# A change to a kernel

A Trainium2 kernel in Tile. Each change is traced through the code before it is run; then its result is given, and at the end why.

## The inputs

From the reference program:

~~~python
D_MODEL = 1024
BATCH = 1
SEQ = 1024
DEPTH = 2
DEC_BATCH = 1
DEC_SEQ = 64
PAST_LEN = 512
CHUNK = 64
CONV_WIDTH = 4
EPS = 1e-6
D_LRU = 512
LRU_BLOCKS = 8
LRU_BLOCK_DIM = D_LRU // LRU_BLOCKS
LRU_C = 8.0
N_ATT_HEADS = 8
N_KV_HEADS = 2
ATT_HEAD_DIM = 64
D_ATT = N_ATT_HEADS * ATT_HEAD_DIM
D_KV = N_KV_HEADS * ATT_HEAD_DIM
N_IDX_HEADS = 4
IDX_DIM = 64
TOPK_MAX = 256
Q_BLOCK = 64
NUM_BUCKETS = 32
MAX_DISTANCE = 128
SSD_HEADS = 16
SSD_HEAD_DIM = 64
D_SSD = SSD_HEADS * SSD_HEAD_DIM
SSD_GROUPS = 2
D_STATE = 128
SSD_CONV_DIM = D_SSD + 2 * SSD_GROUPS * D_STATE
SSD_CHUNK = 64
D_MIX = D_LRU + D_ATT + D_SSD
SPLITS = (D_LRU, D_LRU, D_ATT, D_KV, D_KV, D_ATT, N_IDX_HEADS * IDX_DIM, IDX_DIM, N_IDX_HEADS, D_SSD, SSD_CONV_DIM, SSD_HEADS)
D_IN_PROJ = 2 * D_LRU + 2 * D_ATT + 2 * D_KV + N_IDX_HEADS * IDX_DIM + IDX_DIM + N_IDX_HEADS + D_SSD + SSD_CONV_DIM + SSD_HEADS
kernel_name = 'hymba_lru_dsa_ssd_streaming_step'
~~~

The reference program's inputs, by name, type and shape:

~~~text
x_prompt: float32 [1, 1024, 1024]
x_sample: float32 [1, 64, 1024]
cache_att_k: float32 [2, 1, 512, 2, 64]
cache_att_v: float32 [2, 1, 512, 2, 64]
cache_idx_k: float32 [2, 1, 512, 64]
state_lru_conv: float32 [2, 1, 3, 512]
state_lru_h: float32 [2, 1, 512]
state_ssd_conv: float32 [2, 1, 3, 1536]
state_ssd_h: float32 [2, 1, 16, 64, 128]
norm_w: float32 [2, 1024]
w_in: float32 [2, 1024, 5204]
lru_conv_w: float32 [2, 4, 512]
lru_conv_b: float32 [2, 512]
lru_w_a: float32 [2, 8, 64, 64]
lru_b_a: float32 [2, 512]
lru_w_x: float32 [2, 8, 64, 64]
lru_b_x: float32 [2, 512]
lru_lambda: float32 [2, 512]
att_q_norm: float32 [2, 64]
att_k_norm: float32 [2, 64]
rel_bias: float32 [32, 8]
ssd_conv_w: float32 [2, 4, 1536]
ssd_conv_b: float32 [2, 1536]
ssd_dt_bias: float32 [2, 16]
ssd_a_log: float32 [2, 16]
ssd_d: float32 [2, 16]
ssd_norm: float32 [2, 1024]
w_out: float32 [2, 2048, 1024]
~~~

## The kernel

This version passes the check below. Parts that the changes do not touch are left out, as marked.

~~~python
import numpy as np
from contextlib import ExitStack, contextmanager
import concourse.bass as bass
import concourse.tile as tile
import concourse.bacc as _bacc
from concourse import mybir
from concourse.bass_utils import run_bass_kernel_spmd as _run
from concourse._compat import with_exitstack
F32 = mybir.dt.float32
F32R = mybir.dt.float32r
BF = mybir.dt.bfloat16
I32 = mybir.dt.int32
AF = mybir.ActivationFunctionType
OP = mybir.AluOpType
AX = mybir.AxisListType.X
PSUM = bass.MemoryType.PSUM
DRAM = bass.MemoryType.DRAM
DEPTH = 2
PLAN = ('k0 v0', 'x8 z2 x10 x0 q0 x1 x2 z3 x3 q1 x9 x11 x4 q2 x5 x6 q3 x7',
        's0 z4 s0 s0 a0 s0 z5 s0 s0 a1 s0 z6 s0 s0 a2 s0 z7 s0 s0 a3',
        's1 l0 s1 s1 g0 s1 l1 s1 s1 g1 s1 l2 s1 s1 g2 s1 l3 s1 s1 g3', '')
RATE = 1.95
RAW = 2
U1 = 1
HG = ((0, 2, 4, 5, 6), (3, 5, 7))
KV = 1
YV = (0, 2, 3, 6)
YL = (1, 5, 7)
LATE = 100
AHEAD = 100
LEAD = 200
RB = 2
G2 = 5
IZ = (1, 0, 1, 1, 1, 0, 0)
LENG = (lambda v, g: v, lambda v, g: v)
DM = 1024
TP = 1024
TS = 64
T = TP + TS
PAST = 512
NT = 9
PW = T + 3
RW = T + 6
EIN = 5204
EPS = 1e-6
KTOP = 256
KTOP_S = (PAST + TS) // 4
BIG = float(2.0 ** 100)
FILL = -3.0e38
CH = ((0, 384), (384, 768), (768, T))
O_XL, O_GL, O_Q, O_K, O_V, O_GA, O_QI, O_KI, O_Z, O_XBC, O_DT = (
    0, 512, 1024, 1536, 1664, 1792, 2304, 2560, 2628, 3652, 5188)
BUCKET_FROM = (0, 1, 2, 3, 4, 5, 6, 7, 8, 12, 16, 23, 32, 46, 64, 91)
BLOCKS = [O_KI] + [o + 128 * i for o, n in ((O_QI, 2), (O_XL, 4), (O_GL, 4), (O_Q, 4), (O_K, 1), (O_V, 1), (O_GA, 4),
                                            (O_Z, 8), (O_XBC, 12)) for i in range(n)]
P_DT, P_A, P_D, P_QK, P_ALL = 160, 176, 192, 200, 328
def bucket_table():
    t = np.zeros((32, 384), np.float32)
    for m in range(384):
        rel = m - 255
        n = abs(rel)
        b = max(i for i in range(16) if BUCKET_FROM[i] <= n) + (16 if rel > 0 else 0)
        t[b, m] -= 1.0
        t[15, m] += 1.0
    return t
def rows_of(t):
    return 128 if t < 8 else TS
def pieces(a, b):
    out = []
    if a < TP:
        out.append((a, min(b, TP), a))
    if b > TP:
        s = max(a, TP)
        out.append((s, b, s + 3))
    return out
@with_exitstack
def body(ctx, tc, I, O):
    nc = tc.nc
    V, G, S, PE, SP = nc.vector, nc.gpsimd, nc.scalar, nc.tensor, nc.sync
    def dram(x, off, ap):
        return bass.AP(tensor=x.tensor, offset=x.offset + off, ap=ap)
    def pool(stack, name, **kw):
        kw.setdefault("bufs", 1)
        if kw.get("space") != DRAM:
            kw.setdefault("reuse_waits", "tile")
        return stack.enter_context(tc.tile_pool(name=name, **kw))
    @contextmanager
    def later(n):
        at = tc.cur_priority
        tc.cur_priority = at + n
        yield
        tc.cur_priority = at
# ... lines 93 to 98 left out
    def bank(tag, bufs):
        return psum.tile([128, 512], F32, name=tag, bufs=bufs)
    def mm_bank():
        return bank("mm", 3)
    def tp_bank():
        return bank("tp", 2)
    def s1_bank():
        return bank("s1", 1)
    def s2_bank():
        return bank("s2", 2)
    it = const.tile([128, 128], I32, name="it")
    G.iota(it, pattern=[[1, 128]], base=0, channel_multiplier=-1)
    identr = const.tile([128, 128], F32R, name="identr")
    V.tensor_scalar(identr, it, 0.0, None, op0=OP.is_equal)
    ident = identr.bitcast(F32)
    triu = const.tile([128, 128], F32, name="triu")
    V.tensor_scalar(triu, it, 0.0, None, op0=OP.is_ge)
    ones = const.tile([128, 128], F32, name="ones")
# ... lines 117 to 119 left out
    kb = const.tile([128, 7], F32, name="kb")
    ka = const.tile([128, 7], F32, name="ka")
    kn = const.tile([128, 7], F32, name="kn")
# ... lines 123 to 126 left out
    biasd = drp.tile([8, 128, 384], F32, name="biasd")
    def spread_bias(p):
        tab = p.tile([32, 384], F32, name="tab")
        SP.dma_start(tab, I["bucket_table"])
        rb = p.tile([32, 8], F32, name="rb")
        SP.dma_start(rb, I["rel_bias"])
        bp = s2_bank()
        PE.matmul(bp[:8, :384], rb, tab, start=True, stop=True)
        bv = lay.tile([128, 384], F32, name="g2", bufs=G2)[:8]
        S.activation(bv, bp[:8, :384], AF.Copy)
        SP.dma_start(biasd, bv[:, None, :].to_broadcast([8, 128, 384]))
    def rsqrt(ss, n, scale, tag, rows=128):
        x = small.tile([128, n], F32, name="rs_x" + tag)
        y = small.tile([128, n], F32, name="rs_y" + tag)
        t = small.tile([128, n], F32, name="rs_t" + tag)
        sh = small.tile([128, n], I32, name="rs_s" + tag)
        x, y, t, sh = x[:rows], y[:rows], t[:rows], sh[:rows]
        V.tensor_scalar(x, ss, scale, EPS, op0=OP.mult, op1=OP.add)
        V.tensor_scalar(sh, x.bitcast(I32), 1, None, op0=OP.logical_shift_right)
        V.tensor_scalar(y.bitcast(I32), sh, -1, 0x5f3759df, op0=OP.mult, op1=OP.add)
# ... lines 147 to 151 left out
    def softplus(out, x, n, tag, sign=1.0, where=None):
        e = (where or small).tile([128, n], F32, name="sp_e" + tag, bufs=1)
        z = (where or small).tile([128, n], F32, name="sp_z" + tag, bufs=1)
        z2 = (where or small).tile([128, n], F32, name="sp_z2" + tag, bufs=1)
        q = (where or small).tile([128, n], F32, name="sp_q" + tag, bufs=1)
        S.activation(e, x, AF.Abs)
        S.activation(e, e, AF.Exp, scale=-1.0)
        V.tensor_scalar(z, e, 2.0, None, op0=OP.add)
        V.reciprocal(z, z)
        V.tensor_tensor(z, z, e, op=OP.mult)
        V.tensor_tensor(z2, z, z, op=OP.mult)
        V.tensor_scalar(q, z2, 1.0 / 17, None, op0=OP.mult)
        for i in range(7, 0, -1):
            V.scalar_tensor_tensor(q, q, 1.0 / (2 * i + 1), z2, op0=OP.add, op1=OP.mult)
        V.scalar_tensor_tensor(q, q, 1.0, z, op0=OP.add, op1=OP.mult)
        V.tensor_scalar(z, x, sign, 0.0, op0=OP.mult, op1=OP.max)
        V.scalar_tensor_tensor(out, q, 2.0, z, op0=OP.mult, op1=OP.add)
    def load(block):
        raw = wts.tile([128, 1024], F32, name="wraw", bufs=RB)
        SP.dma_start(raw, block)
        return raw
    def split(raw, eng):
        hi = wts.tile([128, 1024], F32R, name="whi")
        lo = wts.tile([128, 1024], F32R, name="wlo")
        S.activation(hi, raw, AF.Copy)
        eng.tensor_tensor(lo, raw, hi.bitcast(F32), op=OP.subtract)
        return hi.rearrange("p (k c) -> p k c", k=8), lo.rearrange("p (k c) -> p k c", k=8)
    def weights(block, eng=G):
        with tc.high_priority(offset=AHEAD):
            return split(load(block), eng)
    streams = pool(ctx, "streams", side="right")
    def stream(k):
        out = []
        for q in "hl":
            t0 = streams.tile([128, 768], F32R, name=f"st{q}{k}a")
            t1 = streams.tile([128, T - 768], F32R, name=f"st{q}{k}b")
            out.append((t0[:, 0:384], t0[:, 384:768], t1))
        return out
    def three(ps, ws, xs, ci, c0=0):
        hi, lo = ws
        for k, (xh, xl) in enumerate(xs):
            PE.matmul(ps, hi[:, k, :], xh[ci][:, c0:], start=k == 0, stop=False)
            PE.matmul(ps, hi[:, k, :], xl[ci][:, c0:], start=False, stop=False)
            PE.matmul(ps, lo[:, k, :], xh[ci][:, c0:], start=False, stop=k == len(xs) - 1)
    def steps(gen, n=None):
        for _ in gen:
            if n is not None:
                n -= 1
                if n == 0:
                    return
    xd = [drp.tile([128, T], F32, name=f"xd{d}") for d in range(8)]
    X = {}
    stX = ExitStack()
    xpool = pool(stX, "X")
    pk = [lay.tile([128, P_ALL], F32, name=f"pk{l}") for l in range(DEPTH)]
    def load_x(ci):
        a, b = CH[ci]
        for d in range(8):
            X[d, ci] = xpool.tile([128, b - a], F32, name=f"X{d}_{ci}")
            SP.dma_start(X[d, ci], I["x_t"][128 * d:128 * d + 128, a:b])
    def first_sums(ci):
        a, b = CH[ci]
        acc = xpool.tile([128, 384], F32, name="xacc", bufs=2)[:, :b - a]
        for d in range(8):
            sq = xpool.tile([128, 384], F32, name="xsq", bufs=4)[:, :b - a]
            S.activation(sq if d else acc, X[d, ci], AF.Square)
            if d:
                V.tensor_tensor(acc, acc, sq, op=OP.add)
        return token_sums(acc, ci)
    def spread(r, t0, dst):
        dg = lay.tile([128, 384], F32, name="dg")
        for t in range(t0, t0 + 3):
            n = rows_of(t)
            c = (t - t0) * 128
            V.tensor_scalar(dg[:n, c:c + n], ident[:n, :n], r[:n, t - t0:t - t0 + 1], None, op0=OP.mult)
        n = 384 if t0 < 6 else 256
        PE.matmul(dst[:, :n], ones, dg[:, :n], start=True, stop=True)
        if t0 == 6:
            PE.matmul(dst[:, 256:320], ones[:TS], dg[:TS, 256:320], start=True, stop=True)
    def token_sums(sqs, ci):
        ps = s2_bank()
# ... lines 233 to 235 left out
        ss = small.tile([128, 3], F32, name="ssg")
# ... lines 237 to 243 left out
    for l in range(DEPTH):
        L = lambda n: n + str(l)
# ... lines 246 to 250 left out
        parh = lay.tile([128, 72], F32, name="parh")
        sp4 = lay.tile([128, 8], F32, name="sp4")
        stc = lay.tile([128, 104], F32, name="stc")
        shared = lay.tile([128, 2400], F32, name="shared")
        kw_c, qi_0 = shared[:, :T], shared[:, T:2 * T]
        mask, at = [], 0
        for w in nks:
            mask.append(shared.bitcast(BF)[:, at:at + w])
            at += w
        cumd = drp.tile([16, T], F32, name=L("cumd"))
        yad = [drp.tile([128, T], F32, name=L(f"yad{i}_")) for i in range(4)]
        ybd = [drp.tile([128, T], F32, name=L(f"ybd{i}_")) for i in range(4)]
        ycd = [drp.tile([128, T], F32, name=L(f"ycd{i}_")) for i in range(8)]
        gad = drp.tile([128, 4, T], F32, name=L("gad"))
        gzd = [drp.tile([128, 4, T], F32, name=L(f"gzd{i}_")) for i in range(2)]
        xsd = [drp.tile([128, 4, PW], F32, name=L(f"xsd{i}_")) for i in range(3)]
        qnd = drp.tile([128, NT, 512], F32, name=L("qnd"))
        kvd = drp.tile([128, NT, 256], F32, name=L("kvd"))
        H = [stream(d) for d in range(8)]
        def w_in(c):
            return I["w_in"][l, BLOCKS.index(c)]
        with ExitStack() as st:
            pp = pool(st, L("par"), side="right")
            lead = []
            raws = []
            for ci, c in enumerate((O_KI, O_QI)):
                if l:
                    lead.append(weights(w_in(c), LENG[l](V, G)))
                    continue
                load_x(ci)
                if ci == 0:
                    SP.dma_start(pk[0], I["par"][0])
                raws.append(load(w_in(c)))
            if l == 0:
                load_x(2)
                SP.dma_start(pk[1], I["par"][1])
            for ci, (a, b) in enumerate(CH):
                ss = token_sums(sqs[ci], ci) if l else first_sums(ci)
                rp = s1_bank()
                spread(rsqrt(ss, 3, 1.0 / DM, "h"), 3 * ci, rp)
                if raws:
                    lead = [split(raw, V) for raw in raws]
                    raws = []
                for d in range(8):
                    hf = pp.tile([128, 384], F32, name="hf", bufs=4)
                    if (d, ci) in X:
                        x_ = X[d, ci]
                    else:
                        x_ = pp.tile([128, 384], F32, name="xin", bufs=6)
                        SP.dma_start(x_, xd[d][:, a:b])
                    V.scalar_tensor_tensor(hf[:, :b - a], x_, nw[:, d:d + 1], rp[:, :b - a],
                                           op0=OP.mult, op1=OP.mult)
                    S.activation(H[d][0][ci], hf[:, :b - a], AF.Copy)
                    (G if d % 8 in HG[l] else V).tensor_tensor(H[d][1][ci], hf[:, :b - a], H[d][0][ci].bitcast(F32),
                                                      op=OP.subtract)
                with later(LEAD):
                    for ws, dst, skip in zip(lead, (kw_c, qi_0), (0, 256)):
                        c0 = max(skip - a, 0)
                        ps = mm_bank()
                        three(ps[:, c0:b - a], ws, H, ci, c0)
                        S.activation(dst[:, a + c0:b], ps[:, c0:b - a], AF.Copy)
        X = {}
        stX.close()
        stP = ExitStack()
        one = pool(stP, L("one"))
        dt, ctk, te, dec = [one.tile([128, NT, 16], F32, name=n) for n in ("dt", "ctk", "te", "dec")]
        V.tensor_scalar(parh[:, 60:68], par[:, 132:140], 0.5, None, op0=OP.mult)
        softplus(sp4[:, 4:8], par[:, 140:144], 4, "l", sign=-1.0)
        V.tensor_scalar(sp4[:, 0:4], sp4[:, 4:8], -4.0, None, op0=OP.mult)
        V.tensor_scalar(sp4[:, 4:8], sp4[:, 4:8], 4.0, None, op0=OP.mult)
        S.activation(aneg, aneg, AF.Exp)
        V.tensor_scalar(aneg, aneg, -1.0, None, op0=OP.mult)
        V.tensor_scalar(qkw[:, 0, :], qkw[:, 0, :], -0.125, None, op0=OP.mult)
        stS = ExitStack()
        scp = pool(stS, L("sc"), side="right")
        sc = [scp.tile([128, nks[j]], F32, name=f"sc{j}") for j in range(7)]
        topk = [None]
        def projection(c, evac, skip=0):
            ws = weights(w_in(c), V if topk[0] is None else G)
            for ci, (a, b) in enumerate(CH):
                c0 = max(skip - a, 0)
                ps = mm_bank()
                three(ps[:, :b - a - c0], ws, H, ci, c0)
                evac(a + c0, b, ps)
                yield
        def project(c, evac, skip=0):
            steps(projection(c, evac, skip))
            pace()
        owed = [0.0]
        def pace():
            if topk[0] is not None:
                owed[0] += RATE
                n = int(owed[0])
                owed[0] -= n
                with later(LATE):
                    steps(topk[0], n)
        def to_row(dst):
            return lambda a, b, ps: S.activation(dst[:, a:b], ps[:, :b - a], AF.Copy)
        def to_tokens(src, dst):
            for t0, t1 in ((0, 4), (4, 8), (8, 9)):
                ps = tp_bank()
                for t in range(t0, t1):
                    n = rows_of(t)
                    PE.transpose(ps[:n, (t - t0) * 128:(t - t0 + 1) * 128], src[:, t * 128:t * 128 + n], ident)
                n = rows_of(t0)
                S.activation(dst[:n, t0:t1, :], ps[:n, :(t1 - t0) * 128].rearrange("p (t c) -> p t c", c=128), AF.Copy)
        def gate(c, out):
            def evac(a, b, ps):
                g2 = lay.tile([128, 384], F32, name="g2", bufs=G2)[:, :b - a]
                S.activation(g2, ps[:, :b - a], AF.Tanh, scale=0.5)
                V.scalar_tensor_tensor(g2, g2, 1.0, ps[:, :b - a], op0=OP.add, op1=OP.mult)
                SP.dma_start(out[:, a:b], g2)
            return projection(c, evac)
        def z_block(t):
            if t >= 4:
                return gate(O_Z + 128 * t, gzd[1][:, t - 4])
            def evac(a, b, ps):
                g2 = lay.tile([128, 384], F32, name="g2", bufs=G2)[:, :b - a]
                S.activation(g2, ps[:, :b - a], AF.Silu)
                SP.dma_start(gzd[0][:, t, a:b], g2)
            return projection(O_Z + 128 * t, evac)
        def early():
            for t in range(2):
                yield from z_block(t)
        g = nq = hl = None
        def run(plan):
            nonlocal hl
            for w in plan.split():
                kind, i = w[0], int(w[1:])
                if kind in "xX":
# ... lines 381 to 399 left out
        with ExitStack() as st:
# ... lines 401 to 403 left out
            kwt = p.tile([128, NT, 128], F32, name="kwt")
            V.memset(kwt[TS:, 8, :], 0.0)
            kist = p.tile([128, 2, TP + PAST + TS], F32R, name="kist")
# ... lines 407 to 409 left out
            pki = p.tile([128, PAST], F32, name="pki")
            SP.dma_start(pki, I["cache_idx_k"][l])
            S.activation(kist[:, 0, TP:TP + PAST], pki, AF.Copy)
            V.tensor_tensor(kist[:, 1, TP:TP + PAST], pki, kist[:, 0, TP:TP + PAST].bitcast(F32), op=OP.subtract)
            for src, n, c0, w in ((kwt[:, 0:4, 0:64], 128, 0, 4), (kwt[:, 4:8, 0:64], 128, 512, 4),
                                  (kwt[:TS, 8:9, 0:64], TS, TP + PAST, 1)):
                khl = p2.tile([128, 4, 4, 64], F32R, name="khl")
                sb = src[:, :, None, :].to_broadcast([n, w, 2, 64])
                S.activation(khl[:n, :w, 0:2, :], sb, AF.Copy)
                V.tensor_tensor(khl[:n, :w, 2:4, :], sb, khl[:n, :w, 0:2, :].bitcast(F32), op=OP.subtract)
                for part in range(2):
                    ps = tp_bank()
                    for t in range(w):
                        PE.transpose(ps[:, t * n:t * n + n].bitcast(F32R),
                                     khl[:n, t, 2 * part:2 * part + 2, :].rearrange("p a c -> p (a c)"),
                                     identr[:n, :n])
                    S.activation(kist[:, part, c0:c0 + w * n], ps[:, :w * n], AF.Copy)
            zs = early()
            def fill(n):
                if n:
                    with later(LEAD):
                        steps(zs, n)
            qi_1 = cm.tile([128, T], F32, name="cmA")
            project(O_QI + 128, to_row(qi_1), 256)
            qic = [qi_0, qi_1]
            for j, zn in zip((6, 5, 4, 3, 2, 1, 0), IZ):
                fill(zn)
                t = j + 2
                n = rows_of(t)
                ps = tp_bank()
                for i in range(2):
                    PE.transpose(ps[:n, i * 128:(i + 1) * 128], qic[i][:, t * 128:t * 128 + n], ident)
                qhl = p2.tile([128, 4, 2, 64], F32R, name="qhl")
                pv = ps[:n, :256].rearrange("p (h c) -> p h c", h=4)
                S.activation(qhl[:n, :, 0, :], pv, AF.Copy)
                V.tensor_tensor(qhl[:n, :, 1, :], pv, qhl[:n, :, 0, :].bitcast(F32), op=OP.subtract)
                ps = tp_bank()
                for h in range(4):
                    PE.transpose(ps[:, h * n:(h + 1) * n].bitcast(F32R),
                                 qhl[:n, h].rearrange("p a c -> p (a c)"), identr[:n, :n])
                qist = p2.tile([128, 4, 128], F32R, name="qist")
                S.activation(qist[:, :, :n], ps[:, :4 * n].rearrange("p (h q) -> p h q", h=4), AF.Copy)
                base = 0 if j < 6 else TP
                for c0 in range(0, nks[j], 512):
                    c1 = min(c0 + 512, nks[j])
                    for h in range(4):
                        ps = (s2_bank, mm_bank, s2_bank, s1_bank)[h]()
                        for part in range(2):
                            PE.matmul(ps[:n, :c1 - c0], qist[:, h, :n], kist[:, part, base + c0:base + c1],
                                      start=part == 0, stop=part == 1)
                        wq = kwt[:n, t, 64 + h:65 + h]
                        if h == 0:
                            V.tensor_scalar(sc[j][:n, c0:c1], ps[:n, :c1 - c0], 0.0, wq, op0=OP.max, op1=OP.mult)
                            continue
                        r = p2.tile([128, 512], F32, name="relu", bufs=3)
                        S.activation(r[:n, :c1 - c0], ps[:n, :c1 - c0], AF.Relu)
                        V.scalar_tensor_tensor(sc[j][:n, c0:c1], r[:n, :c1 - c0], wq, sc[j][:n, c0:c1],
                                               op0=OP.mult, op1=OP.add)
                if j < 6:
                    G.memset(sc[j][0:64, nks[j] - 64:nks[j]], FILL)
            V.tensor_tensor(dt, kwt[:, :, 112:128], dtb[:, None, :].to_broadcast([128, NT, 16]), op=OP.add)
            dtf = dt.rearrange("p t h -> p (t h)")
            softplus(dtf, dtf, NT * 16, "d", where=p)
            V.memset(dt[TS:, 8, :], 0.0)
            dta = p.tile([128, NT, 16], F32, name="dta")
            V.tensor_tensor(dta, dt, aneg[:, None, :].to_broadcast([128, NT, 16]), op=OP.mult)
            daf = dta.rearrange("p t h -> p (t h)")
            ps = tp_bank()
            PE.matmul(ps[:, 0:144], triu, daf, start=True, stop=True)
            PE.matmul(ps[:, 144:288], ones, daf, start=True, stop=True)
            V.tensor_copy(ctk.rearrange("p t h -> p (t h)"), ps[:, 0:144])
            tef = te.rearrange("p t h -> p (t h)")
            V.tensor_tensor(tef, ps[:, 144:288], ctk.rearrange("p t h -> p (t h)"), op=OP.subtract)
            S.activation(tef, tef, AF.Exp)
            S.activation(dec.rearrange("p t h -> p (t h)"), ps[:, 144:288], AF.Exp)
            cumt = cm.tile([128, T], F32, name="cmA")[:16]
            for t0, t1 in ((0, 4), (4, 8), (8, 9)):
                ps = tp_bank()
                w = 0
                for t in range(t0, t1):
                    n = rows_of(t)
                    PE.matmul(ps[:16, w:w + n], dta[:n, t, :], triu[:n, :n], start=True, stop=True)
                    w += n
                S.activation(cumt[:, t0 * 128:t0 * 128 + w], ps[:16, :w], AF.Copy)
            SP.dma_start(cumd, cumt)
            if l == 0:
                spread_bias(p)
        steps(zs)
        def select():
            by_act = range(3, 7)
            f = {n: scp.tile([128, 7], F32, name=n) for n in ("cnt", "kq", "lim", "sg", "thr")}
            f.update({n: scp.tile([128, 7], I32, name=n) for n in ("M", "cand", "keep", "half")})
            V.memset(f["cnt"], 0.0)
            V.memset(f["M"], 0)
            def part(j):
                return 128 if j < 6 else TS
            def col(name, j):
                return f[name][:part(j), j:j + 1]
            def count(j, thr, out, op):
                n = part(j)
                junk = scp.tile([128, 1024], BF, name="junk", bufs=2)[:n, :nks[j]]
                V.tensor_scalar(junk, sc[j][:n], thr, None, op0=op, op1=OP.add, accum_out=out)
                return junk
            def signs(j, cand, out):
                n = part(j)
                junk = scp.tile([128, 1024], BF, name="junka", bufs=2)[:n, :nks[j]]
                S.activation(junk, sc[j][:n], AF.Sign, scale=-1.0, bias=cand, accum_out=out)
            def flip(j):
                V.tensor_scalar(sc[j][:part(j)], sc[j][:part(j)], col("sg", j), None, op0=OP.mult)
            for j in range(7):
                count(j, 0.0, col("cnt", j), OP.is_ge)
            V.tensor_tensor(f["kq"], ka, kb, op=OP.add)
            V.tensor_tensor(f["sg"], f["cnt"], f["kq"], op=OP.is_ge)
            V.tensor_tensor(f["kq"], f["sg"], kb, op=OP.mult)
            V.tensor_tensor(f["kq"], f["kq"], ka, op=OP.add)
            V.tensor_scalar(f["sg"], f["sg"], 2.0, -1.0, op0=OP.mult, op1=OP.add)
            V.tensor_tensor(f["lim"], kn, f["kq"], op=OP.subtract)
            V.tensor_tensor(f["lim"][:, 3:], f["lim"][:, 3:], f["kq"][:, 3:], op=OP.subtract)
            for j in range(7):
                flip(j)
            yield
            for bit in range(30, -1, -1):
                V.tensor_scalar(f["cand"], f["M"], 1 << bit, None, op0=OP.bitwise_or)
                for j in range(7):
                    c = col("cand", j).bitcast(F32)
                    if j in by_act:
                        signs(j, c, col("cnt", j))
                    else:
                        count(j, c, col("cnt", j), OP.is_lt)
                V.tensor_tensor(f["keep"], f["cnt"], f["lim"], op=OP.is_le)
                V.copy_predicated(f["M"], f["keep"], f["cand"])
                yield
            M, half, cand, keep = [f[n][:, 3:] for n in ("M", "half", "cand", "keep")]
            V.tensor_scalar(half, M, 0xffff, None, op0=OP.bitwise_and)
            V.tensor_scalar(half, half, 1, None, op0=OP.add)
            V.tensor_scalar(cand, M, 16, None, op0=OP.logical_shift_right)
            V.tensor_scalar(keep, half, 16, None, op0=OP.logical_shift_right)
# ... lines 547 to 555 left out
            for j in range(7):
# ... lines 557 to 560 left out
                eq = scp.tile([128, 1024], BF, name="junk", bufs=2)[:n, :nks[j]]
                V.tensor_scalar(eq, sc[j][:n], thr, None, op0=OP.is_equal)
                need = small.tile([128, 1], F32, name="need")
                V.tensor_scalar(need[:n], col("cnt", j), 1.0, float(kk[j] - nks[j]), op0=OP.mult, op1=OP.add)
                V.tensor_tensor_scan(sc[j][:n], ones[:n, 0:1].to_broadcast([n, nks[j]]), eq, 0.0,
                                     op0=OP.mult, op1=OP.add)
                V.scalar_tensor_tensor(eq, sc[j][:n], need[:n], eq, op0=OP.is_le, op1=OP.mult)
                V.tensor_tensor(le, le, eq, op=OP.subtract)
                V.tensor_scalar(mask[j][:n], le, BIG, None, op0=OP.mult)
                yield
        def normed(pl, n1, n2, off, wi, dst, c0):
            cmb = pl.tile([128, NT * 128], F32, name=n1)[:, :T]
            project(off, to_row(cmb))
            qt = pl.tile([128, NT * 128], F32, name=n2).rearrange("p (t h c) -> p t h c", t=NT, h=2)
            V.memset(qt[TS:, 8], 0.0)
            qss = small.tile([128, NT, 2], F32, name="qss")
            V.memset(qss[TS:, 8], 1.0)
            for t0 in (0, 3, 6):
# ... lines 579 to 581 left out
                                 cmb[:, t * 128:t * 128 + rows_of(t)], ident)
                qsq = lay.tile([128, 384], F32, name="g2", bufs=G2).rearrange("p (t h c) -> p t h c", t=3, h=2)
                for f, e, n in ((0, 3, 128),) if t0 < 6 else ((0, 2, 128), (2, 3, TS)):
                    pv = ps[:n, f * 128:e * 128].rearrange("p (t h c) -> p t h c", h=2, c=64)
                    S.activation(qsq[:n, f:e], pv, AF.Square)
                    V.tensor_tensor(qt[:n, t0 + f:t0 + e], pv,
                                    qkw[:n, wi:wi + 1, None, :].to_broadcast([n, e - f, 2, 64]), op=OP.mult)
                    V.tensor_reduce(qss[:n, t0 + f:t0 + e], qsq[:n, f:e], axis=AX, op=OP.add)
            qr = rsqrt(qss.rearrange("p t h -> p (t h)"), 2 * NT, 1.0 / 64, "q")
            qb = qr.rearrange("p (t h) -> p t h", h=2)[:, :, :, None].to_broadcast([128, NT, 2, 64])
            (V if wi else G).tensor_tensor(qt, qt, qb, op=OP.mult)
            SP.dma_start(dst[:, :, c0:c0 + 128], qt.rearrange("p t h c -> p t (h c)"))
            return qt.rearrange("p t h c -> p t (h c)")
        def kv_out(nm, src):
            SP.dma_start(O[nm + "_p"][l, 0].rearrange("(t p) g d -> p t (g d)", p=128), src[:, 0:8, :])
            SP.dma_start(O[nm + "_s"][l, 0].rearrange("p g d -> p (g d)"), src[:TS, 8, :])
        def key_block():
            kv_out("att_k", normed(nq, "cmB", "qt", O_K, 1, kvd, 0))
        def value_block():
            cmb = nq.tile([128, NT * 128], F32, name="cmB")[:, :T]
            project(O_V, to_row(cmb))
            vt_ = nq.tile([128, NT, 128], F32, name="qt")
            to_tokens(cmb, vt_)
            kv_out("att_v", vt_)
            SP.dma_start(kvd[:, 0:8, 128:256], vt_[:, 0:8])
            SP.dma_start(kvd[:TS, 8, 128:256], vt_[:TS, 8])
        topk[0] = select()
        def ssd_inputs(g, tt):
            p = sa
            n = rows_of(tt)
            tok = tt * 128
            pad = tok + (3 if tt == 8 else 0)
            g8 = slice(8 * g, 8 * g + 8)
            xsc = p.tile([128, 4, 128], F32, name="xsc")
            SP.dma_start(xsc[:, :, :n], xsd[g][:, :, pad:pad + n])
            bc = p.tile([128, 2, 128], F32, name="bc")
            SP.dma_start(bc[:, :, :n], xsd[2][:, g:g + 3:2, pad:pad + n])
            cumB = p.tile([128, 8, 128], F32, name="cumB")
            SP.dma_start(cumB[:n, :, :n], cumd[None, g8, tok:tok + n].to_broadcast([n, 8, n]))
            eB = None
            if tt:
                eB = p.tile([128, 4, 128], F32, name="eB")
                for b in range(2):
                    SP.dma_start(eB[64 * b:64 * b + 64, :, :n],
                                 dram(cumd, (8 * g + b) * T + tok, [[0, 64], [2 * T, 4], [1, n]]))
                S.activation(eB[:, :, :n], eB[:, :, :n], AF.Exp)
            B_, C_ = bc[:, 0, :n], bc[:, 1, :n]
            ps = tp_bank()
            PE.matmul(ps[:n, :n], B_, C_, start=True, stop=True)
            PE.transpose(ps[:n, 128:256], B_, ident)
            cbm = p.tile([128, 128], F32, name="cbm")
            V.tensor_tensor(cbm[:n, :n], ps[:n, :n], triu[:n, :n], op=OP.mult)
            bt = p.tile([128, 128], F32, name="bt")
            S.activation(bt[:n], ps[:n, 128:256], AF.Copy)
            ps = tp_bank()
            for i in range(4):
                PE.transpose(ps[:n, i * 128:(i + 1) * 128], xsc[:, i, :n], ident)
            pv = ps[:n].rearrange("p (h c) -> p h c", h=8)
            xdt = p.tile([128, 8, 64], F32, name="xdt")
            V.tensor_tensor(xdt[:n], pv, dt[:n, tt, g8][:, :, None].to_broadcast([n, 8, 64]), op=OP.mult)
            xde = p.tile([128, 8, 64], F32, name="xde")
            G.tensor_tensor(xde[:n], xdt[:n], te[:n, tt, g8][:, :, None].to_broadcast([n, 8, 64]), op=OP.mult)
            G.tensor_tensor(xsc[:, :, :n], xsc[:, :, :n], dcol[:, 4 * g:4 * g + 4][:, :, None].to_broadcast([128, 4, n]),
                            op=OP.mult)
            for h in range(8):
                V.tensor_scalar(cumB[:n, h, :n], cumB[:n, h, :n], ctk[:n, tt, 8 * g + h:8 * g + h + 1], 0.0,
                                op0=OP.subtract, op1=OP.min)
            cB = cumB[:n, :, :n]
            S.activation(cB, cB, AF.Exp)
            V.tensor_tensor(cB, cB, cbm[:n, None, :n].to_broadcast([n, 8, n]), op=OP.mult)
            return xsc, C_, eB, bt, xdt, xde, cB
        def ssd(g):
            p = sa
            hT = None
            g8 = slice(8 * g, 8 * g + 8)
            order = [0, 1, 2, 3, 4, 5, 8, 6, 7]
            ready = ssd_inputs(g, 0)
            for k, tt in enumerate(order):
                ci = min(tt // 3, 2)
                a0, b0 = CH[ci]
                n = rows_of(tt)
                tok = tt * 128
                cc = tok - a0
                xsc, C_, eB, bt, xdt, xde, cB = ready
                if k + 1 < len(order):
                    ready = ssd_inputs(g, order[k + 1])
                if k % 3 == 0:
                    yC = p.tile([128, 4, 384], F32, name="yC", bufs=1)
                    sqs = p.tile([128, 384], F32, name="sqS", bufs=1)
                gz = p.tile([128, 4, 128], F32, name="gz", bufs=1)
                SP.dma_start(gz[:, :, :n], gzd[g][:, :, tok:tok + n])
                if tt == 8:
                    hp = hT
                    hT = p.tile([128, 512], F32, name="hS", bufs=1)
                    SP.dma_start(hT, I["state_ssd_h"][l, :, 512 * g:512 * g + 512])
                sps = s2_bank()
                PE.matmul(sps, bt[:n], xde[:n].rearrange("p h c -> p (h c)"), start=True, stop=True)
                hn = p.tile([128, 512], F32, name="hT", bufs=3)
                if tt == 0:
                    V.tensor_copy(hn, sps)
                else:
                    G.tensor_tensor(hn.rearrange("p (h c) -> p h c", h=8), hT.rearrange("p (h c) -> p h c", h=8),
                                    dec[:, tt, g8][:, :, None].to_broadcast([128, 8, 64]), op=OP.mult)
                    V.tensor_tensor(hn, hn, sps, op=OP.add)
                yv = yC[:, :, cc:cc + n]
                if tt:
                    yo = s2_bank().rearrange("p (i c) -> p i c", i=4)
                    for i in range(4):
                        PE.matmul(yo[:, i, :n], hT[:, 128 * i:128 * i + 128], C_, start=True, stop=True)
                    V.tensor_tensor(eB[:, :, :n], eB[:, :, :n], yo[:, :, :n], op=OP.mult)
                yd = s1_bank().rearrange("p (i c) -> p i c", i=4)
                for i in range(4):
                    for b in range(2):
                        PE.matmul(yd[64 * b:64 * b + 64, i, :n], xdt[:n, 2 * i + b, :], cB[:, 2 * i + b, :],
                                  start=True, stop=True)
                if tt:
                    V.tensor_tensor(eB[:, :, :n], eB[:, :, :n], yd[:, :, :n], op=OP.add)
                    V.tensor_tensor(yv, xsc[:, :, :n], eB[:, :, :n], op=OP.add)
                else:
                    V.tensor_tensor(yv, xsc[:, :, :n], yd[:, :, :n], op=OP.add)
                hT = hp if tt == 8 else hn
                if tt >= 7:
                    SP.dma_start(O["ssd_h_p" if tt == 7 else "ssd_h_s"][l, :, 512 * g:512 * g + 512], hn)
                V.scalar_tensor_tensor(yv, yv, (1.0, 0.5)[g], gz[:, :, :n], op0=OP.mult, op1=OP.mult)
                sq = p.tile([128, 4, 128], F32, name="sq4", bufs=1)
                S.activation(sq[:, :, :n], yv, AF.Square)
                G.tensor_tensor(sq[:, 0:2, :n], sq[:, 0:2, :n], sq[:, 2:4, :n], op=OP.add)
                G.tensor_tensor(sqs[:, cc:cc + n], sq[:, 0, :n], sq[:, 1, :n], op=OP.add)
                yield
                if k % 3 < 2:
                    continue
                w = b0 - a0
                ss = token_sums(sqs, ci)
                r = rsqrt(ss, 3, 1.0 / 512, "g")
# ... lines 716 to 722 left out
        PCH = ((0, 384), (384, 768), (768, PW))
        def conv_project(pl, off, state0, nt, t, c0, use):
            raw = pl.tile([128, RW], F32, name="raw", bufs=RAW)
# ... lines 726 to 728 left out
            def evac(a, b, ps):
                ci = at[0]
                at[0] += 1
                if ci < 2:
                    S.activation(raw[:, a + 3:b + 3], ps[:, :b - a], AF.Copy)
                else:
                    S.activation(raw[:, a + 3:TP + 3], ps[:, :TP - a], AF.Copy)
                    S.activation(raw[:, TP + 6:RW], ps[:, TP - a:b - a], AF.Copy)
                    V.tensor_copy(stc[:, c0 + t:c0 + t + 2 * nt + 1:nt], raw[:, TP:TP + 3])
                    V.tensor_copy(stc[:, c0 + 3 * nt + t:c0 + 5 * nt + t + 1:nt], raw[:, RW - 3:RW])
                use(raw[:, PCH[ci][0]:], ci)
            project(off + 128 * t, evac)
        def conv4(pl, raw, u, w, wbase, wstride, bias, spare):
            n = u.shape[-1]
            S.activation(u, raw[:, 0:n], AF.Identity, scale=w[:, wbase:wbase + 1], bias=bias)
            if spare:
                u1 = pl.tile([128, 384], F32, name="u1", bufs=U1)[:, :n]
                S.activation(u1, raw[:, 1:n + 1], AF.Copy, scale=w[:, wbase + wstride:wbase + wstride + 1])
                G.tensor_tensor(u, u, u1, op=OP.add)
            for j in range(2 if spare else 1, 4):
                V.scalar_tensor_tensor(u, raw[:, j:j + n], w[:, wbase + j * wstride:wbase + j * wstride + 1], u,
                                       op0=OP.mult, op1=OP.add)
        def xbc(t):
            def use(raw, ci):
                a, b = PCH[ci]
                u = cv.tile([128, 384], F32, name="u", bufs=3)[:, :b - a]
                conv4(cv, raw, u, par, t, 12, par[:, 48 + t:49 + t], False)
                xs = cv.tile([128, 384], F32, name="xs", bufs=3)[:, :b - a]
                S.activation(xs, u, AF.Silu)
                SP.dma_start(xsd[t // 4][:, t % 4, a:b], xs)
            conv_project(cv, O_XBC, 60, 12, t, 24, use)
        def lru(c):
            gw = lrl.tile([128, 2, 128], F32, name="gw")
            SP.dma_start(gw, I["lru_w"][l, c])
            xc = lrr.tile([128, NT * 128], F32, name="xc")[:, :PW]
            tr = lrr.tile([128, NT * 128], F32, name="tr")[:, :PW]
            ti = lrr.tile([128, NT * 128], F32, name="ti")[:, :PW]
            def use(raw, ci):
                a, b = PCH[ci]
                conv4(lrl, raw, xc[:, a:b], par, 112 + c, 4, par[:, 128 + c:129 + c], True)
                for gi, tt in enumerate((tr, ti)):
                    ps = s2_bank()
                    PE.matmul(ps[:, :b - a], gw[:, gi, :], xc[:, a:b], start=True, stop=True)
                    S.activation(tt[:, a:b], ps[:, :b - a], AF.Tanh, scale=0.5,
                                 bias=parh[:, 60 + 4 * gi + c:61 + 4 * gi + c])
            conv_project(lrl, O_XL, 148, 4, c, 0, use)
            th = lrl.tile([128, PW], F32, name="thl")
            sq = lrl.tile([128, PW], F32, name="sql")
            S.activation(th, tr, AF.Tanh, scale=sp4[:, 4 + c:5 + c], bias=sp4[:, 4 + c:5 + c])
            S.activation(tr, tr, AF.Exp, scale=sp4[:, c:c + 1], bias=sp4[:, c:c + 1])
            S.activation(sq, tr, AF.Square)
            V.scalar_tensor_tensor(sq, sq, 1.0, th, op0=OP.add, op1=OP.mult)
            S.activation(sq, sq, AF.Sqrt, scale=0.25)
            V.scalar_tensor_tensor(ti, ti, 1.0, xc, op0=OP.add, op1=OP.mult)
            V.tensor_tensor(sq, sq, ti, op=OP.mult)
# ... lines 784 to 789 left out
        def lru_gate(c, h):
            gl = lrl.tile([128, T], F32, name="gl")
            def evac(a, b, ps):
                S.activation(gl[:, a:b], ps[:, :b - a], AF.Tanh, scale=0.5)
                V.scalar_tensor_tensor(gl[:, a:b], gl[:, a:b], 1.0, ps[:, :b - a], op0=OP.add, op1=OP.mult)
            project(O_GL + 128 * c, evac)
            V.scalar_tensor_tensor(gl[:, :TP], h[:, :TP], 0.5, gl[:, :TP], op0=OP.mult, op1=OP.mult)
            V.scalar_tensor_tensor(gl[:, TP:], h[:, TP + 3:], 0.5, gl[:, TP:], op0=OP.mult, op1=OP.mult)
            SP.dma_start(yad[c], gl)
# ... lines 799 to 826 left out
        EA, EB = G, G
        def y_tile(Y, srcs, k, ci, late=False):
            a, b = CH[ci]
            if late:
                s_ = sqp.tile([128, 320], F32, name="yl", bufs=2)
            else:
                s_ = lay.tile([128, 384], F32, name="g2", bufs=G2)[:, :b - a]
            SP.dma_start(s_, srcs[k][:, a:b])
            if k % 8 in YV:
                V.tensor_copy(Y[k][0][ci], s_)
            else:
                S.activation(Y[k][0][ci], s_, AF.Copy)
            (V if k % 8 in YL else G).tensor_tensor(Y[k][1][ci], s_, Y[k][0][ci].bitcast(F32), op=OP.subtract)
        def out_proj(half, Y, chunks, done, eng=G):
            for d in range(8):
                ws = weights(I["w_out"][l, half, d], eng)
                for ci in chunks:
                    a, b = CH[ci]
                    ps = mm_bank()
                    three(ps[:, :b - a], ws, Y, ci)
                    done(d, ci, a, b, ps)
        kst = kp.tile([128, 2, 2, TP + PAST + TS], F32R, name="kst")
        vt = kp.tile([128, 13, 128], F32, name="vt")
        def near_bias(g):
            nb = kp.tile([128, 4, 256], F32, name="nb")
            SP.dma_start(nb, bass.AP(tensor=biasd.tensor, offset=biasd.offset + 4 * g * 128 * 384 + 127,
                                     ap=[[383, 128], [128 * 384, 4], [1, 256]]))
            V.tensor_scalar(nb[0:64, :, 192:256], nb[0:64, :, 192:256], BIG, None, op0=OP.add)
            return nb
# ... lines 856 to 859 left out
        kf, kc_ = [p.tile([128, 1024], F32, name="lg", bufs=8) for _ in range(2)]
# ... lines 861 to 863 left out
        ks_ = kp.tile([128, 1, 128], F32, name="ks")
        SP.dma_start(ks_[:TS, 0], kvd[:TS, 8, 0:128])
        def keys(g, t0, w):
            n = TS if t0 == 12 else 128
            kb_ = (ks_ if t0 == 12 else kf)[:n, t0 % 12:t0 % 12 + w, 64 * g:64 * g + 64][:, :, None, :].to_broadcast([n, w, 2, 64])
            khl = p.tile([128, 2, 4, 64], F32R, name="pT")
            S.activation(khl[:n, :w, 0:2, :], kb_, AF.Copy)
            V.tensor_tensor(khl[:n, :w, 2:4, :], kb_, khl[:n, :w, 0:2, :].bitcast(F32), op=OP.subtract)
            ps = tp_bank()
            kc = khl.rearrange("p t a c -> p (t a c)")
# ... lines 874 to 881 left out
        def all_keys(g):
            for t, w in ((0, 2), (2, 2), (4, 2), (6, 2), (12, 1)):
                keys(g, t, w)
            past = kc_[:, PAST * g:PAST * g + PAST]
            S.activation(kst[:, g, 0, TP:TP + PAST], past, AF.Copy)
            V.tensor_tensor(kst[:, g, 1, TP:TP + PAST], past, kst[:, g, 0, TP:TP + PAST].bitcast(F32), op=OP.subtract)
        all_keys(0)
        def reach(t):
            if t < 8:
                return 0, 128 * (t + 1), min(256, 128 * (t + 1)), (0 if t else 128)
            return TP, PAST + TS, 192, 0
        def queries(t, g):
            nq = rows_of(t)
            qn = p.tile([128, 4, 64], F32, name="qn", bufs=1)
            SP.dma_start(qn[:nq].rearrange("p h c -> p (h c)"), qnd[:nq, t, 256 * g:256 * g + 256])
            qhl = p.tile([128, 4, 2, 64], F32R, name="qhl2", bufs=1)
            S.activation(qhl[:nq, :, 0, :], qn[:nq], AF.Copy)
            V.tensor_tensor(qhl[:nq, :, 1, :], qn[:nq], qhl[:nq, :, 0, :].bitcast(F32), op=OP.subtract)
            qst = p.tile([128, 4, 128], F32R, name="qst", bufs=3)
            qf = qhl.rearrange("p h a c -> p h (a c)")
# ... lines 902 to 906 left out
        def weigh(t, g, qst):
# ... lines 908 to 910 left out
            mk = mask[t - 2] if t >= 2 else None
            parts = [(c, min(c + 512, far), False) for c in range(0, far, 512)]
            if parts and parts[-1][1] - parts[-1][0] + near <= 512:
                banks = [[x] for x in parts[:-1]] + [[parts[-1], (far, nk, True)]]
            else:
                banks = [[x] for x in parts] + [[(far, nk, True)]]
            mx = p.tile([128, 4, 4], F32, name="mx")
            sm = p.tile([128, 4], F32, name="sm")
            ri = p.tile([128, 4], F32, name="ri")
            lgs = []
            for h in range(4):
                lg = p.tile([128, 1024], F32, name="lg", bufs=8)
                lgs.append(lg)
                k_ = 0
                if mk is not None:
                    nbm = p.tile([128, 256], F32, name="nbm")
# ... lines 927 to 930 left out
                for bank_ in banks:
# ... lines 932 to 936 left out
                    for f, e, varies in bank_:
                        V.tensor_tensor_reduce(lg[:nq, f:e], ps[:nq, f - a:e - a], nbm if varies else mk[:nq, f:e], 1.0,
                                               3.0e38 if k_ == 0 else mx[:nq, h, k_ - 1:k_], OP.add, OP.min,
                                               mx[:nq, h, k_:k_ + 1])
                        k_ += 1
                S.activation(lg[:nq, :nk], lg[:nq, :nk], AF.Exp, scale=-1.0, bias=mx[:nq, h, k_ - 1:k_],
                             accum_out=sm[:nq, h:h + 1])
                V.reciprocal(ri[:nq, h:h + 1], sm[:nq, h:h + 1])
                V.tensor_scalar(lg[:nq, :nk], lg[:nq, :nk], ri[:nq, h:h + 1], None, op0=OP.mult)
            return lgs
        def values(t, g, lgs):
            nq = rows_of(t)
            nk = reach(t)[1]
            ga = p.tile([128, 2, 128], F32, name="ga", bufs=1)
# ... lines 951 to 953 left out
            for j in range(nb_):
                n = min(128, nk - 128 * j)
                ps = tp_bank()
                for i, h in enumerate((0, 2, 1, 3)):
                    PE.transpose(ps[:n, i * nq:(i + 1) * nq], lgs[h][:nq, j * 128:j * 128 + n], ident[:nq, :nq])
                pT = p.tile([128, 4, 128], F32, name="pT")
# ... lines 960 to 967 left out
        def add_x(d, ci, a, b, ps):
            xr = lay.tile([128, 384], F32, name="g2", bufs=G2)[:, :b - a]
            SP.dma_start(xr, xd[d][:, a:b] if l else I["x_t"][128 * d:128 * d + 128, a:b])
            V.tensor_tensor(xr, xr, ps[:, :b - a], op=OP.add)
            SP.dma_start(xd[d][:, a:b], xr)
# ... lines 973 to 985 left out
        Y = [stream(k) for k in range(8)]
# ... lines 987 to 992 left out
        Y = [stream(k) for k in range(8)]
        if not last:
            sqs = [sqp.tile([128, 384], F32, name=f"sqs{ci}") for ci in range(2)]
        def add_last(d, ci, a, b, ps):
            w = b - a
            if last or ci < 2:
                x_ = obp.tile([128, 384], F32, name="xl", bufs=4)[:, :w]
            else:
                x_ = xpool.tile([128, 320], F32, name=f"Xc{d}")
# ... lines 1002 to 1004 left out
            if not last:
# ... lines 1006 to 1008 left out
                else:
                    t_ = obp.tile([128, 384], F32, name="sqt", bufs=2)[:, :w]
# ... lines 1011 to 1021 left out
        if not last:
            xpool = pool(stX, L("X"))
            sqs.append(xpool.tile([128, 384], F32, name="sqs2"))
# ... lines 1025 to 1057 left out
_OUTS = [("h_t", (DM, T)), ("att_k_p", (2, 1, TP, 2, 64)), ("att_v_p", (2, 1, TP, 2, 64)), ("idx_k_p", (2, 1, TP, 64)),
         ("att_k_s", (2, 1, TS, 2, 64)), ("att_v_s", (2, 1, TS, 2, 64)), ("idx_k_s", (2, 1, TS, 64)),
         ("stc", (2, 128, 104)), ("ssd_h_p", (2, 128, 1024)), ("ssd_h_s", (2, 128, 1024))]
def unpacked(o):
    h = o["h_t"].T
    st = o["stc"].transpose(0, 2, 1)
    lc, sc_, lh = (2, 1, 3, 512), (2, 1, 3, 1536), (2, 1, 512)
    sh = lambda n: np.ascontiguousarray(o[n].transpose(0, 2, 1)).reshape(2, 1, 16, 64, 128)
    col = lambda a, b, shape: np.ascontiguousarray(st[:, a:b]).reshape(shape)
    return (np.ascontiguousarray(h[None, :TP]), np.ascontiguousarray(h[None, TP:]),
            o["att_k_p"], o["att_v_p"], o["idx_k_p"], col(0, 12, lc), col(96, 100, lh), col(24, 60, sc_), sh("ssd_h_p"),
            o["att_k_s"], o["att_v_s"], o["idx_k_s"], col(12, 24, lc), col(100, 104, lh), col(60, 96, sc_), sh("ssd_h_s"))
def kernel(**inputs):
    nc = _bacc.Bacc("TRN2", target_bir_lowering=False, num_devices=1, dynamic_dma_scratch_size=1024)
    I, arrays = {}, {}
    for n, a in packed(inputs).items():
        I[n] = nc.dram_tensor(f"in_{n}_dram", a.shape, mybir.dt.from_np(a.dtype), kind="ExternalInput").ap()
        arrays[f"in_{n}_dram"] = a
    O = {n: nc.dram_tensor(f"out_{n}_dram", s, F32, kind="ExternalOutput").ap() for n, s in _OUTS}
    with tile.TileContext(nc, schedule_with_timeline_sim=True) as tc:
        body(tc, I, O)
    r = _run(nc, [arrays], core_ids=[0])
    return unpacked({n: np.asarray(r.results[0][f"out_{n}_dram"]).reshape(s) for n, s in _OUTS})
~~~

## The check

Each version is built for the chip and then run in the instruction-level simulator with its race detector on. The run must end, and the outputs must be finite and agree with the reference within bounds. A version can fail by a data race, a semaphore race, a deadlock, NaN or inf, wrong values, a read of memory that it has not written, or a refusal by the build. The simulator fills memory that was never written with NaN and refuses most reads of bytes that still belong to an earlier tile. Tile gives a tile its slot at its first write; tiles of one tag take their slots in the order in which the code first writes them, while other ready work may be reordered; a deadlock over slots is found when the kernel is built.

## Change 1, to the kernel above

~~~diff
--- before.py
+++ after.py
@@ -313,7 +313,7 @@
         stX.close()
         stP = ExitStack()
         one = pool(stP, L("one"))
-        dt, ctk, te, dec = [one.tile([128, NT, 16], F32, name=n) for n in ("dt", "ctk", "te", "dec")]
+        dt, nctk, te, dec = [one.tile([128, NT, 16], F32, name=n) for n in ("dt", "nctk", "te", "dec")]
         V.tensor_scalar(parh[:, 60:68], par[:, 132:140], 0.5, None, op0=OP.mult)
         softplus(sp4[:, 4:8], par[:, 140:144], 4, "l", sign=-1.0)
         V.tensor_scalar(sp4[:, 0:4], sp4[:, 4:8], -4.0, None, op0=OP.mult)
@@ -477,9 +477,10 @@
             ps = tp_bank()
             PE.matmul(ps[:, 0:144], triu, daf, start=True, stop=True)
             PE.matmul(ps[:, 144:288], ones, daf, start=True, stop=True)
-            V.tensor_copy(ctk.rearrange("p t h -> p (t h)"), ps[:, 0:144])
+            ncf = nctk.rearrange("p t h -> p (t h)")
+            V.tensor_scalar(ncf, ps[:, 0:144], -1.0, None, op0=OP.mult)
             tef = te.rearrange("p t h -> p (t h)")
-            V.tensor_tensor(tef, ps[:, 144:288], ctk.rearrange("p t h -> p (t h)"), op=OP.subtract)
+            V.tensor_tensor(tef, ps[:, 144:288], ncf, op=OP.add)
             S.activation(tef, tef, AF.Exp)
             S.activation(dec.rearrange("p t h -> p (t h)"), ps[:, 144:288], AF.Exp)
             cumt = cm.tile([128, T], F32, name="cmA")[:16]
@@ -643,12 +644,10 @@
             G.tensor_tensor(xde[:n], xdt[:n], te[:n, tt, g8][:, :, None].to_broadcast([n, 8, 64]), op=OP.mult)
             G.tensor_tensor(xsc[:, :, :n], xsc[:, :, :n], dcol[:, 4 * g:4 * g + 4][:, :, None].to_broadcast([128, 4, n]),
                             op=OP.mult)
+            cB = cumB[:n, :, :n]
             for h in range(8):
-                V.tensor_scalar(cumB[:n, h, :n], cumB[:n, h, :n], ctk[:n, tt, 8 * g + h:8 * g + h + 1], 0.0,
-                                op0=OP.subtract, op1=OP.min)
-            cB = cumB[:n, :, :n]
-            S.activation(cB, cB, AF.Exp)
-            V.tensor_tensor(cB, cB, cbm[:n, None, :n].to_broadcast([n, 8, n]), op=OP.mult)
+                S.activation(cB[:, h, :], cB[:, h, :], AF.Exp, bias=nctk[:n, tt, 8 * g + h:8 * g + h + 1])
+            V.scalar_tensor_tensor(cB, cB, 1.0, cbm[:n, None, :n].to_broadcast([n, 8, n]), op0=OP.min, op1=OP.mult)
             return xsc, C_, eB, bt, xdt, xde, cB
         def ssd(g):
             p = sa
~~~

### Trace

1. Diff inventory.
   - Hunk 1: the `one` pool tile `ctk` becomes `nctk`, same shape [128, 9, 16] F32, same single slot.
   - Hunk 2: `V.tensor_copy` out of `ps[:, 0:144]` becomes `V.tensor_scalar(ncf, ps[:, 0:144], -1.0, ...)`. The `tef` subtraction becomes an addition of `ncf`.
   - Hunk 3: eight Vector subtract/min instructions and one wide Exp become eight Exp activations with `bias=nctk[...]`. The mask multiply becomes `scalar_tensor_tensor(..., 1.0, cbm, op0=min, op1=mult)`.
   - No new tag, bank, DMA or loop is added.

2. Is the space or the naming disturbed? The tile is 9·16·4 = 576 bytes per partition before and after. The printed readers of the old name were the `tef` line and the `cumB` loop, and both are rewritten. The left-out part of `ssd` cannot be checked for another use.

3. Who writes `nctk` before its first read? `V.tensor_scalar(ncf, ps[:, 0:144], -1.0, ...)` writes all 144 columns on all 128 partitions. The triu matmul produces 128 output partitions, so `ps[:, 0:144]` is full. `dta` is finite in tile 8's upper half because of `V.memset(dt[TS:, 8, :], 0.0)`. The first read, in `ssd_inputs(g, 0)`, comes much later in the code, and Tile tracks it as a cross-engine dependency from Vector to Scalar.

4. Signs. Old: te argument = total − ctk. New: total + (−ctk), the same fp32 value. Old exponent: cumB − ctk. New: 1.0·cumB + nctk, the same difference. The Trainium skill's ScalarE page gives `func(scale * in + bias)` as one fused multiply-add with one rounding. With scale 1 this is the same rounded difference.

5. Operand legality. The PSUM reads have one PSUM tensor input each: `ps[:, 0:144]` in the negation, and `ps[:, 144:288]` with SBUF `ncf` in the sum. The activation bias is a [n, 1] fp32 slice in SBUF, matching the n partitions of `cB[:, h, :]`. `cB` is `cumB[:n, :, :n]`, so for tt = 8 each activation covers 64 partitions × 64 columns; for tt = 0 it covers 128 × 128. The final instruction has inputs [n, 8, n] and a broadcast `cbm[:n, None, :n]`, a form the old `tensor_tensor` also carried, now with an immediate scalar 1.0. Both SBUF inputs start at partition 0, so the quadrant hang condition does not arise.

6. Ordering on `cumB`. The DMA writes `cumB[:n, :, :n]`. Activations h = 0, 1, ..., 7 each rewrite in place a disjoint slice: h = 0 uses bias column 8g, h = 4 uses 8g+4, h = 7 uses 8g+7. The Vector instruction reads all eight slices afterwards. Tile's access history places the DMA wait before h = 0 and the Scalar wait before the Vector instruction. For g = 1 and h = 7 the index is 15, the last column. The matmuls into `yd` read `cB[:, 2*i+b, :]` after that. Nothing is left unordered.

7. The wide Exp also supplied one step for the whole tile; now eight smaller ones run on Scalar. They share the Exp function, so no different table function is introduced. PSUM banks are not touched by them.

8. Range of the exponent. Partition s holds source token s, and column q holds cum[q]. The decays are negative: `aneg` is −exp(a), and dt is a softplus, thus positive. So cum falls with the token index. For q ≥ s the difference is at most zero up to rounding. For q < s it is positive: cum[q] − cum[s] = sum over s of dt·|A| from q+1 to s.

9. Did the old code bound this? Yes: `op0=OP.subtract, op1=OP.min` with 0.0 came before Exp, so every Exp result was at most 1. The new code applies Exp first and min with 1.0 afterwards.

10. How large is the argument? At s = 127, q = 0 it is the sum of 127 terms dt·|A|. fp32 Exp overflows above about 88.7, so a mean dt·|A| of 0.70 per token is enough. The reference's chunk is 64, but the kernel's tile is 128 tokens, doubling the span. The inputs are printed only by name, type and shape, so the values cannot be computed exactly. With dt = 0.1 and |A| = 8 the sum is already about 102; with softplus values near 0.7 and |A| = 1 it is 89. Sixteen heads in two layers and nine tiles give many chances, and one head suffices.

11. Would the overflow damage the result? min(inf, 1.0) = 1.0, and `cbm` is zero for q < s through triu, so the product is 0. There is no inf·0, because the min comes first. On the kept side values are at most 1 after the clamp, and the diagonal still clamps a rounding excess. So the final values stay right even if the intermediate is inf.

12. That leaves the intermediate itself. The Exp output written to `cumB` would be inf in the discarded triangle. The ScalarE page's special results do not turn a positive overflow into a finite value: +Inf maps to +Inf, and the high saturation of Exp is not stated as finite. An inf on the way counts as a failure in the list. The surrounding code uses finite stand-ins: `FILL = -3.0e38`, `BIG = 2.0 ** 100`, and 3.0e38 as the min seed.

13. Other Exp calls on these sums: `te` has argument total − cum ≤ 0, `dec` has total ≤ 0, `eB` has cum ≤ 0. None changed its bound.

14. Weighing. Naming, space, ordering, signs and operand rules close. The single open place is `S.activation(cB[:, h, :], ..., AF.Exp, bias=nctk...)` on the q < s triangle, where the argument is unbounded above. If decays are mild the version passes with correct values; with strong decay heads over 128 tokens the Exp reaches inf before the min. The forecast is an inf on the way, first met in the early tiles of `ssd`, with a pass as the substantial alternative.

Verdict before the run: it produces NaN or inf (chance of passing: 42 in 100).

### Result

The version produced NaN or inf.

~~~text
NonfiniteError: dt.float32@cumB_4469_set+128:[[1024, 128], [1, 128]]_acted has 137 nonfinite elements, 0.836181640625%
~~~

## Trying a fix

Step 12 names the fault: the 137 nonfinite elements of `cumB`, 0.836 percent of 128 × 128, are Exp overflows in one [128, 128] head slice. The later min cannot undo that write. The argument needs its zero ceiling before Exp; one wide min supplies it and keeps the bias form.

~~~diff
--- before.py
+++ after.py
@@ -646,4 +646,6 @@
                             op=OP.mult)
             cB = cumB[:n, :, :n]
+            V.scalar_tensor_tensor(cB, nctk[:n, tt, g8][:, :, None].to_broadcast([n, 8, n]), -1.0, cB,
+                                   op0=OP.mult, op1=OP.min)
             for h in range(8):
                 S.activation(cB[:, h, :], cB[:, h, :], AF.Exp, bias=nctk[:n, tt, 8 * g + h:8 * g + h + 1])
~~~

The added instruction stores min(cum[q], cum[s]), so adding the bias `nctk` gives at most zero and every Exp stays finite. Kept entries change only by the clamp the original also made. Tile orders DMA, Vector, then Scalar on `cumB`; no tile or bank is added, and both inputs start at partition 0. The remaining risks are the broadcast first operand and a different schedule; both look small. Chance of passing: 91 in 100.

The patched version passed the check.

The pass confirms that a ceiling on the argument before Exp is enough in the simulator; the patched version was not run on a chip. The patch removes the nonfinite values that the check reports and keeps the negated bias, at the price of one wide Vector instruction that the eight activations wait for. The min with 1.0 in the mask multiply stays, although the argument is now at most zero; no run tested removing it.

## Why change 1 failed

The message shows that the check refuses the nonfinite output of this activation. By the code only elements with q < s can overflow, and there `cbm` is zero, yet a later mask does not excuse them. In the original kernel, `op1=OP.min` with 0.0 stood before the Exp and protected these lines.

By the arithmetic a chip would likely give right outputs from the failing version: min(inf, 1.0) is 1.0, and the triu zero makes it 0. That assumes that Vector's min takes inf as a value above 1.0; the failing version was not run on a chip.

The trace in hindsight. Steps 8 to 12 decided it. Step 3 is false in "The first read, in `ssd_inputs(g, 0)`, comes much later": the first read is the Vector addition `V.tensor_tensor(tef, ps[:, 144:288], ncf, op=OP.add)`, right after the write. Its conclusion that the data is written first still holds. The magnitudes in step 10 were examples; the failing run settles that the inputs do reach overflow within one 128-token tile. Step 12's doubt about Exp's high saturation is settled for the simulator only.

To carry over. When a clamp is moved from before an Exp to after it, bound the Exp's argument over the masked half of the tile too, since this checker rejects a nonfinite intermediate even if a later min and mask would remove it.
